# A change to a kernel

A Trainium2 kernel in Tile. Each change is traced through the code before it is run; then its result is given, and at the end why.

## The inputs

From the reference program:

~~~python
D_MODEL = 2048
BATCH = 1
SEQ = 256
DEPTH = 2
GRID_W = 64
CTX_LEN = 256
N_MIXERS = 2
N_RET_LAYERS = (DEPTH + 1) // 2
N_ATTN_LAYERS = DEPTH // 2
RET_HEADS = 8
RET_DK = D_MODEL // RET_HEADS
RET_DV = 2 * RET_DK
RET_CHUNK = 128
RET_QK_W = RET_HEADS * RET_DK
RET_V_W = RET_HEADS * RET_DV
RET_IN = 2 * RET_QK_W + 2 * RET_V_W
ATTN_HEADS = 16
ATTN_KV_HEADS = 4
ATTN_HEAD_DIM = D_MODEL // ATTN_HEADS
ATTN_GROUP = ATTN_HEADS // ATTN_KV_HEADS
WINDOW = 128
ATTN_BLOCK = 128
ATTN_Q_W = ATTN_HEADS * ATTN_HEAD_DIM
ATTN_KV_W = ATTN_KV_HEADS * ATTN_HEAD_DIM
ATTN_IN = 2 * ATTN_Q_W + 2 * ATTN_KV_W
ROPE_BASE = 10000.0
EPS = 1e-6
NEG_INF = -1e30
DEPTH_2 = 1
MEM_LEN = 256
HEAD_DIM = 128
MOBA_HEADS = 8
MOBA_BLOCK = 256
MOBA_TOPK = 3
MOBA_Q_CHUNK = 16
DIL_CONFIGS = ((128, 1), (512, 4), (2048, 16))
DIL_HEADS_PER_GROUP = 4
MEM_HEADS = 4
MEM_HEAD_DIM = 256
ROPE_THETA = 10000.0
RMS_EPS = 1e-6
NEG = -1e30
N_BRANCH = 3
W_A = MOBA_HEADS * HEAD_DIM
def setup_inputs(seed=0):
    out = dict(first_inputs(seed))
    for name, value in second_inputs(seed + 1).items():
        if name != "x":
            out[name + "_2"] = value
    return out
def setup_inputs(seed=0):
    import zlib
    import numpy as np
    out = dict(_drawn_inputs(seed))
    spreads = {}
    factors = {'ada_b': 5.337,
     'ret_norm_gain': 2.804,
     'attn_q_gain': 8.0,
     'attn_k_gain': 8.0,
     'attn_sink': 8.0,
     'norm_in_g_2': 6.421,
     'norm_mem_g_2': 8.0}
    for name, (base, spread) in spreads.items():
        noise = np.random.default_rng([zlib.crc32(name.encode()), seed]).standard_normal(out[name].shape)
        drawn = base * np.exp(spread * noise) if base else spread * noise
        out[name] = __import__('jax').numpy.asarray(drawn.astype(out[name].dtype))
    for name, factor in factors.items():
        out[name] = (out[name] * factor).astype(out[name].dtype)
    return out
~~~

## The kernel

This version passes the check below. Parts that the changes do not touch are left out, as marked.

~~~python
from collections import deque
from contextlib import ExitStack
import numpy as np
import concourse.bass as bass
import concourse.tile as tile
from concourse import mybir
from concourse._compat import with_exitstack
F16 = mybir.dt.float16
F32 = mybir.dt.float32
F32R = mybir.dt.float32r
AF = mybir.ActivationFunctionType
ALU = mybir.AluOpType
AX = mybir.AxisListType
P = 128
D = 2048
NT = 256
# ... lines 17 to 19 left out
C_ID = 0
C_RROPE = 128
C_AROPE = C_RROPE + 1024
C_SROPE = C_AROPE + 512
C_MWIN = C_SROPE + 512
# ... lines 25 to 30 left out
def _constants():
# ... lines 32 to 57 left out
    def mask(ok):
        return np.where(ok, f(0), f(NEG)).astype(f).reshape(P, -1)
    cst[:, C_MWIN : C_MWIN + 512] = mask(np.abs(d) <= 128)
    cst[:, C_MCAUS : C_MCAUS + 512] = mask(d >= 0)
    for g, (w, r) in enumerate(((128, 1), (512, 4), (2048, 16))):
        o = C_MDIL + g * 512
        cst[:, o : o + 512] = mask((d >= 0) & (d <= w) & (d % r == 0))
# ... lines 65 to 67 left out
    iot = np.stack([np.maximum(r, 0), np.maximum(-r, 0), 128 + u - p, 384 - u + p], 1)
    return cst, iot.reshape(P, -1).astype(np.float16)
class Unit:
    def __init__(self, pieces):
        self.pieces = pieces
        self.raw = None
class Step:
# ... lines 75 to 80 stand in the diff
    nc = tc.nc
    V, S, PE, G, SY = nc.vector, nc.scalar, nc.tensor, nc.gpsimd, nc.sync
    cp = ctx.enter_context(tc.tile_pool(name="cp", bufs=1))
    rg = ctx.enter_context(tc.tile_pool(name="rg", bufs=1))
    tp = ctx.enter_context(tc.tile_pool(name="tp", bufs=1))
    wp = ctx.enter_context(tc.tile_pool(name="wp", bufs=3))
    ps_g = ctx.enter_context(tc.tile_pool(name="ps_g", bufs=8, space=bass.MemoryType.PSUM))
    dp = ctx.enter_context(tc.tile_pool(name="dp", bufs=1, space=bass.MemoryType.DRAM))
    ctx.enter_context(tc.manual_schedule())
    cnt = [0]
    def nm(s):
        cnt[0] += 1
        return f"{s}_{cnt[0]}"
    def reg(i, shape, dt=F32):
        return rg.tile([P] + list(shape), dt, tag=f"c{i}", name=nm(f"c{i}"))
    def et(shape=(512,), dt=F32):
        return tp.tile([P] + list(shape), dt, tag="e", name=nm("e"), bufs=4)
    def bt(shape=(512,), dt=F32):
        return tp.tile([P] + list(shape), dt, tag="b", name=nm("b"), bufs=5)
    def rrt(shape, dt=F32):
        return tp.tile([P] + list(shape), dt, tag="rr", name=nm("rr"))
    def iot_(shape, dt=F32):
        return tp.tile([P] + list(shape), dt, tag="io", name=nm("io"))
    def st(shape):
        return tp.tile([P] + list(shape), F32, tag="s", name=nm("s"), bufs=12)
    def pg(shape=(512,)):
        return ps_g.tile([P] + list(shape), F32, tag="g", name=nm("g"))
    def pa(shape=(512,)):
        return ps_g.tile([P] + list(shape), F32, tag="g", name=nm("a"))
    def const(shape, name, dt=F32):
        return cp.tile([P] + list(shape), dt, tag=name, name=name)
    def f32(ap):
        return ap.bitcast(F32)
    def split(src, H, L):
        S.copy(H, src)
        V.tensor_sub(L, src, f32(H))
    def mm3(ps, a, b, start, stop):
        PE.matmul(ps, a[0], b[0], start=start, stop=False)
        PE.matmul(ps, a[0], b[1], start=False, stop=False)
        PE.matmul(ps, a[1], b[0], start=False, stop=stop)
    bgq = deque()
    steps = []
    def pump(n):
        while n and bgq:
            try:
                next(bgq[0])
                n -= 1
            except StopIteration:
                bgq.popleft()
    def drain():
        while bgq:
            pump(1)
    flags = set()
    def drain_until(flag):
        while flag not in flags:
            pump(1)
    def ada_unit(W, r0, c0, fn):
        steps.append(Step(Unit([(0, 512, W[r0 : r0 + 512, c0 : c0 + 512])]), None, fn))
    def gemm(W, units, cols, mode, prov, done, nt=2, interleave=None, narrow=False):
        box = {}
        mine = []
        nm_ = 4 if mode == "B" else nt
        nk = 4 * len(units)
        pack = 2 if mode == "B" and narrow else 1
        def make(hs, u, half):
            def fn(wH, wL):
                if hs == 0:
                    box["ps"] = []
                for m in range(nm_):
                    if hs == 0:
                        if pack == 1:
                            box["ps"].append(pg())
                        elif m % 2 == 0:
                            bank = pg([2, NT])
                            box["ps"] += [bank[:, 0], bank[:, 1]]
                    ps = box["ps"][m]
                    head, tail = m % pack == 0, m % pack == pack - 1
                    for q in range(2):
                        kt = 4 * u + 2 * half + q
                        first = hs == 0 and q == 0
                        last = hs * 2 + q == nk - 1
                        if mode == "B":
                            w = (wH[:, q, m * P : m * P + P], wL[:, q, m * P : m * P + P])
                            pieces = prov(kt)
                            for H, L, o, n in pieces:
                                mm3(ps[:, o : o + n], w, (H, L), first and head and o == 0, last and tail and o == pieces[-1][2])
                        else:
                            mm3(ps, prov(kt, m), (wH[:, q], wL[:, q]), first, last)
                if hs * 2 + 2 == nk:
                    done(box["ps"])
            return fn
        hs = 0
        for u in units:
            un = Unit([(o, n, W[u * 512 : u * 512 + 512, c0 : c0 + n]) for o, (c0, n) in _offs(cols)])
            for half in range(2):
                s = Step(un, half, make(hs, u, half))
                steps.append(s)
                mine.append(s)
                hs += 1
            if interleave:
                interleave()
        return mine
    def _offs(cols):
        o, r = 0, []
        for c0, n in cols:
            r.append((o, (c0, n)))
# ... lines 187 to 202 stand in the diff
        rows(v2, 48 * l, A["ada_b"][l], 48)
    rows(v2, 96, A["attn_q_gain"][0], 1)
# ... lines 205 to 219 stand in the diff
    V.memset(one32, 1.0)
    ones = const([P], "ones", F32R)
    V.tensor_copy(ones, one32)
    one64 = et([64])
    V.memset(one64, 0.0)
    V.memset(one64[:, 32:33], 1.0)
    sel = const([64], "sel", F32R)
    V.tensor_copy(sel, one64)
    cT = const([KT, 32], "cT")
    V.memset(cT, 0.0)
    vec1 = const([96], "vec1")
    vec2 = const([98], "vec2")
    ngain = vec1[:, 0:32]
    memg = vec1[:, 32:48]
    ing = vec1[:, 48:64]
    retg = vec1[:, 64:96]
    adab = vec2[:, 0:96]
    qgain = vec2[:, 96:97]
    kgain = vec2[:, 97:98]
    tv = pa([P])
    PE.transpose(tv, v1, ident)
# ... lines 241 to 264 stand in the diff
        W = A["ada_w"][l]
        def unit(u):
            def fn(raw):
                if u == 0:
                    box["ps"] = pa()
                for j in range(4):
                    PE.matmul(
# ... lines 272 to 278 left out
                if u == 3:
                    bgq.appendleft(fin())
            return fn
        def fin():
            e = et()
            S.copy(e, box["ps"])
            yield
            yield
            t = pa([4, 4, 32])
            for f in range(4):
                PE.transpose(t[:, f], e[:, f * P : f * P + P], ident)
            m = st([4, 2])
            V.tensor_reduce(m, t[:, :, :, 0:2].rearrange("p f j i -> p f i j"), axis=AX.X, op=ALU.add)
            which, f0 = c // 4, (c % 4) * 4
            b0 = l * 48 + c * 4
            dst = mods[l][which][:, f0 : f0 + 4, :]
            bias = adab[:, b0 : b0 + 4].unsqueeze(2).to_broadcast([P, 4, 2])
            if which == 1:
                gb = ngain[:, l * 16 + f0 : l * 16 + f0 + 4].unsqueeze(2).to_broadcast([P, 4, 2])
                V.tensor_tensor(m, m, bias, op=ALU.add)
                V.scalar_tensor_tensor(dst, m, 1.0, gb, op0=ALU.add, op1=ALU.mult)
            else:
                V.tensor_tensor(dst, m, bias, op=ALU.add)
            if after:
                after()
        return [lambda u=u: ada_unit(W, u * 512, c * 512, unit(u)) for u in range(4)]
    mkD = dp.tile([8, P, NT], F32, name="mkD")
    mvD = dp.tile([2, P, 1024], F32, name="mvD")
    xD = dp.tile([4, P, 4, 512], F32, name="xD")
    yD = dp.tile([8, P, 4, 512], F32, name="yD")
# ... lines 309 to 359 stand in the diff
            for t in range(4):
                PE.transpose(ps[:, t * P : t * P + P], xn[t][:, f * P : f * P + P], ident)
            if f % 2:
                S.copy(xT[f // 4][:, f % 4], ps)
            else:
                V.tensor_copy(xT[f // 4][:, f % 4], ps)
            if f % 4 == 3:
                G.dma_start(xD[f // 4], xT[f // 4])
            yield
    xH, xL = [None] * 4, [None] * 4
    def gen_h(j):
        xH[j] = reg(j, [4, 512], F32R)
        xL[j] = reg(4 + j, [4, 512], F32R)
        sh, sc, _ = mods[0]
        for k in range(4):
            kt = 4 * j + k
            t = et()
            V.tensor_tensor(t, xT[j][:, k], rb0, op=ALU.mult)
            for i in range(2):
# ... lines 379 to 390 stand in the diff
            prov=lambda kt: [(mH[kt // 8][:, kt % 8], mL[kt // 8][:, kt % 8], 0, NT)], done=done, narrow=True,
        )
    def mem_v(c):
# ... lines 394 to 400 stand in the diff
            prov=lambda kt, m: (
                mH[kt // 8][:, kt % 8, m * P : m * P + P],
                mL[kt // 8][:, kt % 8, m * P : m * P + P],
            ),
            done=done,
        )
    rW = A["ret_w_in"][0]
    iot = iot_([4, 384], F16)
    G.dma_start(iot.rearrange("p a b -> p (a b)"), A["iota"])
    def load_rrope():
        R["rope"] = rrt([2, 2, NT])
        G.dma_start(R["rope"].rearrange("p a b c -> p (a b c)"), A["consts"][:, C_RROPE : C_RROPE + 1024])
    def xprov(kt):
        return [(xH[kt // 4][:, kt % 4], xL[kt // 4][:, kt % 4], 0, 512)]
    def xprovA(kt, m):
# ... lines 416 to 429 left out
                V.tensor_tensor(raw, ps[m][:, 0:NT], R["rope"][:, 0, m % 2], op=ALU.mult)
                V.tensor_tensor(sw, sw, R["rope"][:, 1, m % 2], op=ALU.mult)
# ... lines 432 to 452 left out
    def ret_S(h):
# ... lines 454 to 462 left out
        V.tensor_tensor(G1, G1, G2, op=ALU.add)
# ... lines 464 to 466 left out
        for t in range(2):
# ... lines 468 to 478 left out
            raw = bt()
            V.scalar_tensor_tensor(raw[:, 0:NT], ps[:, 0:NT], 0.0625, G1[:, u0 : u0 + NT], op0=ALU.mult, op1=ALU.mult)
            V.scalar_tensor_tensor(raw[:, NT:512], ps[:, NT:512], 0.0625, E[:, u0 : u0 + NT], op0=ALU.mult, op1=ALU.mult)
            split(raw, PH[:, t * 512 : t * 512 + 512], PL[:, t * 512 : t * 512 + 512])
            yield
        ps = pa([2, NT])
# ... lines 485 to 490 left out
                    d == 0,
                    d == 1,
                )
        raw = bt()
        for t in range(2):
            u0 = P - P * t
# ... lines 497 to 510 stand in the diff
    def ret_PV(h):
        vH, vL, PH, PL = R["vH"], R["vL"], R["PH"], R["PL"]
        o = R["o"] = reg(13, [4, 512])
        acc = None
        for j in range(4):
            ps = pa()
# ... lines 517 to 533 left out
            S.copy(o[:, j], ps)
            sq = bt()
            S.activation(sq, ps, AF.Square)
            if acc is None:
                acc = sq
            else:
                V.tensor_tensor(acc, acc, sq, op=ALU.add)
            yield
        R["r"] = yield from sum_bc(acc, 512, 512)
        yield
    def ret_Y(h):
# ... lines 545 to 547 left out
            V.tensor_tensor(o[:, j], o[:, j], sg[:, j], op=ALU.mult)
            if j % 2:
                yield
        G.dma_start(yD[h], o)
        yield
    def at(step, fn):
        step.pre.append(fn)
    ada0 = [ada_chunk(0, c) for c in range(12)]
    ada1 = [ada_chunk(1, c) for c in range(12)]
    def run_now(lst):
# ... lines 558 to 588 stand in the diff
            t = part[name] = reg(region, [4, 512])
            for m in range(4):
                S.copy(t[:, m], ps[m])
        return done
    def part_in(name, done):
        def f(ps):
            for m in range(4):
                V.tensor_tensor(ps[m], ps[m], part[name][:, m], op=ALU.add)
            done(ps)
        return f
    def qk_cols(h):
        return [(h * 256, 256), (2048 + h * 256, 256)]
    def v_cols(h):
# ... lines 602 to 619 stand in the diff
    for h in range(8):
        if h:
            gemm(rW, range(4), qk_cols(h), "B", xprov, ret_qk_done(h), interleave=sp)
            gemm(rW, range(4), v_cols(h), "A", xprovA, ret_v_done(h), nt=4, interleave=sp)
        gemm(rW, range(4), g_cols(h), "B", xprov, ret_g_done(h), interleave=sp)
    oW = A["ret_w_out"][0]
    yH, yL = [None] * 4, [None] * 4
    X1 = {}
    ystage = deque()
# ... lines 629 to 631 left out
    def y_load(kt):
        e = (rrt if (kt // 2) % 2 == 0 else iot_)([2, 512])
        G.dma_start(e, yD[kt // 4][:, kt % 4 : kt % 4 + 2])
        ystage.append(e)
    def y_split(kt):
# ... lines 637 to 640 left out
        split(ystage.popleft(), yH[h][:, j : j + 2], yL[h][:, j : j + 2])
    def y_prefetch(base, kt0):
        gem = [s for s in steps if s.half is not None]
        for i in range(8):
            kt = kt0 + 2 * i
            b = gem[gem.index(base) + i - 2]
            at(b, lambda kt=kt: y_split(kt))
            b = gem[gem.index(base) + i - 4]
            b.post.append(lambda kt=kt: y_load(kt))
    def x1_alloc():
        drain()
        X1["l"] = [reg(8, [8, NT]), reg(9, [8, NT])]
        X1["c"] = [reg(10, [8, NT]), reg(11, [8, NT])]
        for q in range(4):
            f0 = (q % 2) * 4
            G.dma_start(X1["l"][q // 2][:, f0 : f0 + 4], xD[q][:, :, 0:NT])
            G.dma_start(X1["c"][q // 2][:, f0 : f0 + 4], xD[q][:, :, NT:512])
# ... lines 658 to 679 stand in the diff
            if c == 0:
                y_prefetch(mine[0], 16 * half)
                if half == 0:
                    at(mine[6], x1_alloc)
    while adaq:
        adaq.popleft()()
# ... lines 686 to 713 stand in the diff
        ]
    def h1pl(kt):
        return h1p(kt)[:1]
    def h1pA(kt, m):
        k = "lc"[m // 2]
        s = slice((m % 2) * P, (m % 2) * P + P)
        return (h1["H"][k][kt // 8][:, kt % 8, s], h1["L"][k][kt // 8][:, kt % 8, s])
    T = {}
    def rope_sw(dst, src, w):
        for a in range(0, P, 2 * w):
# ... lines 724 to 746 stand in the diff
            V.tensor_tensor(e[:, 0], e[:, 0], T["rope"][:, 1], op=ALU.mult)
            V.tensor_tensor(k, k, T["rope"][:, 0], op=ALU.mult)
            V.tensor_tensor(k, k, e[:, 0], op=ALU.add)
            split(kr[:, m], kH[:, m], kL[:, m])
            yield
    def at_v_done(ps):
        T["vH"] = reg(14, [4, 512], F32R)
# ... lines 754 to 770 stand in the diff
            s = slice(2 * i, 2 * i + 2)
            split(qr[:, 1, s], sq[:, 0, s], sq[:, 1, s])
        yield
        yield
        ps = pa([NT])
        for h in range(4):
            for i in range(2):
                PE.matmul(ps[0:32], sel[:, 32 - h : 64 - h], sq[:, i, h], start=h + i == 0, stop=h + i == 4)
        e = et([NT])
        S.copy(e[0:32], ps[0:32])
        sw = [et([2, NT]), et([2, NT])]
        for i in range(2):
            s = slice(2 * i, 2 * i + 2)
            rope_sw(sw[i], qr[:, 0, s], 32)
        yield
        ps = pa([2, 32])
        for t in range(2):
            PE.transpose(ps[:, t], e[0:32, t * P : t * P + P], ident[0:32, 0:32])
        rq = st([2, 4])
        S.activation(rq, ps[:, :, 0:4], AF.Sqrt, scale=1.0 / P, bias=epsb)
        V.reciprocal(rq, rq)
        V.tensor_scalar(rq, rq, SCALE, None, op0=ALU.mult)
        yield
        qHL = reg(11, [2, 4, NT], F32R)
        for h in range(4):
            w = sw[h // 2][:, h % 2]
            q = qr[:, 0, h]
            G.tensor_tensor(w, w, T["rope"][:, 1], op=ALU.mult)
            G.tensor_tensor(q, q, T["rope"][:, 0], op=ALU.mult)
            G.tensor_tensor(q, q, w, op=ALU.add)
            if h % 2:
# ... lines 802 to 808 stand in the diff
            lambda h: [(T["kH"][:, g], T["kL"][:, g])],
            lambda h, t: (T["vH"][:, t, g * P : g * P + P], T["vL"][:, t, g * P : g * P + P]),
            512, 1,
            lambda h, i: rq[:, i, h : h + 1],
            T["mask"],
            lambda h: g * 4 + h,
            lambda h, j: T["go"][:, 1, h],
            9,
        )
    def attend(nh, qf, kf, vf, nk, nd, scale, mask, sink, of, ptreg):
# ... lines 819 to 825 left out
        def scores(h):
            mx = st([2])
            qs, ks = qf(h), kf(h)
            if nk == NT:
                sb, pb = bt([2, NT]), pa([2, NT])
# ... lines 831 to 833 left out
            for i in range(2):
# ... lines 835 to 837 left out
                if nk > NT:
                    sc = scale(h, i)
# ... lines 840 to 854 left out
        def softmax(h):
# ... lines 856 to 859 left out
            if sink is not None:
                es = st([2])
# ... lines 862 to 896 left out
    def at_g_done(g):
        def done(ps):
            for m in range(4):
                S.activation(T["go"][:, 0, m], ps[m][:, 0:NT], AF.Silu)
            bgq.append(at_y(g))
        return done
    def at_y(g):
        if g == 0:
            Y1["H"] = [reg(4, [8, NT], F32R), reg(5, [8, NT], F32R)]
            Y1["L"] = [reg(6, [8, NT], F32R), reg(7, [8, NT], F32R)]
        o = T["go"][:, 1]
        for i in range(2):
            s = slice(2 * i, 2 * i + 2)
            V.tensor_tensor(o[:, s], o[:, s], T["go"][:, 0, s], op=ALU.mult)
# ... lines 911 to 926 stand in the diff
    gt1 = mods[1][2]
    def out1_done(c):
        def done(ps):
            if c == 0:
                drain()
                X2["T"] = [reg(12, [8, NT]), reg(13, [8, NT])]
                for i in range(2):
                    G.dma_start(X2["T"][i], x1D[i])
                X2["H"] = [reg(0, [8, NT], F32R), reg(1, [8, NT], F32R)]
                X2["L"] = [reg(2, [8, NT], F32R), reg(3, [8, NT], F32R)]
            for m in range(4):
                f = c * 4 + m
                x = X2["T"][f // 8][:, f % 8]
                V.scalar_tensor_tensor(x, ps[m][:, 0:NT], gt1[:, f, 0:1], x, op0=ALU.mult, op1=ALU.add)
                H, L = X2["H"][f // 8][:, f % 8], X2["L"][f // 8][:, f % 8]
                S.activation(H, x, AF.Copy, scale=ing[:, f : f + 1])
                V.scalar_tensor_tensor(L, x, ing[:, f : f + 1], f32(H), op0=ALU.mult, op1=ALU.subtract)
            for m in range(4):
                f = c * 4 + m
                x = X2["T"][f // 8][:, f % 8]
                sq = et([NT]) if f else bt([NT])
                S.activation(sq, x, AF.Square)
# ... lines 949 to 951 left out
                    V.tensor_tensor(X2["acc"], X2["acc"], sq, op=ALU.add)
# ... lines 953 to 955 left out
    def x2_norm():
# ... lines 957 to 959 left out
        rm = rrt([2, 2, NT])
# ... lines 961 to 963 left out
            V.tensor_tensor(X2["rope"][:, i], X2["rope"][:, i], rb, op=ALU.mult)
# ... lines 965 to 978 left out
        V.tensor_reduce(r, q, axis=AX.X, op=ALU.add)
        S.activation(r, r, AF.Sqrt, scale=1.0 / D, bias=epsb)
        X2["rc"] = const([2], "rc2")
        V.reciprocal(X2["rc"], r)
        yield
    pW = A["attn_w_out"][0]
    for c in range(4):
        mine = gemm(pW, range(4), [(c * 512, 512)], "B", y1p, out1_done(c), narrow=True)
        if c == 0:
            at(mine[6], drain)
    bW = A["w_in_2"][0]
    def h2p(kt):
        return [(X2["H"][kt // 8][:, kt % 8], X2["L"][kt // 8][:, kt % 8], 0, NT)]
    def h2pA(kt, m):
        s = slice(m * P, m * P + P)
        return (X2["H"][kt // 8][:, kt % 8, s], X2["L"][kt // 8][:, kt % 8, s])
    B = {}
    def rope_done(name, region):
        def done(ps):
            if name == "q":
                drain()
            t = B[name] = reg(region, [2, 4, NT], F32R)
# ... lines 1001 to 1013 stand in the diff
            t = B[name] = reg(region, [2, 2, 512], F32R)
            for m in range(2):
                H, L = t[:, 0, m], t[:, 1, m]
                rc = X2["rc"][:, m : m + 1]
                S.activation(H, ps[m], AF.Copy, scale=rc)
                V.scalar_tensor_tensor(L, ps[m], rc, f32(H), op0=ALU.mult, op1=ALU.subtract)
# ... lines 1020 to 1022 left out
    def gate_done(func, name, then=None):
        def done(ps):
            if func == AF.Sigmoid:
                drain()
            t = B[name] = iot_([4, NT])
            for m in range(4):
                V.tensor_tensor(t[:, m], ps[m][:, 0:NT], X2["rb"], op=ALU.mult)
# ... lines 1030 to 1053 left out
            V.scalar_tensor_tensor(s[:, h], ps, SCALE, B["mask"], op0=ALU.mult, op1=ALU.add)
# ... lines 1055 to 1117 left out
    def qm_done(c):
        def done(ps):
            drain()
# ... lines 1121 to 1193 left out
    M = {}
# ... lines 1195 to 1200 left out
    def proj_done(c, i):
        def done(ps):
# ... lines 1203 to 1205 left out
            acc = M["acc"]
# ... lines 1207 to 1219 left out
    for c in range(4):
        for i, (o, W, n, pr) in enumerate(
            ((15360, A["w_proj_m_2"][0], 2, ymp), (13312, A["w_proj_b_2"][0], 1, ybp), (11264, A["w_proj_a_2"][0], 2, yap))
        ):
            gemm(bW, range(4), [(o + c * 512, 512)], "B", h2p, gate_done(AF.Sigmoid, "gate"), narrow=True)
            gemm(W, range(n), [(c * 512, 512)], "B", pr, proj_done(c, i), narrow=True)
            if c == 0 and i == 0:
                steps[-2 * n].pre.append(lambda: drain())
# ... lines 1228 to 1231 left out
    def fin_done(c):
        def done(ps):
# ... lines 1234 to 1243 left out
            if c == 3:
                r, r2 = st([2]), st([2])
# ... lines 1246 to 1259 left out
    units = []
# ... lines 1261 to 1268 left out
            u.raw = wp.tile([P, 4, 512], F32, tag="raw", name=nm("raw"))
# ... lines 1270 to 1274 left out
    def split_to(n, last):
        while state[0] < min(n, len(products)):
# ... lines 1277 to 1280 left out
            H = wp.tile([P, 2, 512], F32R, tag="wH", name=nm("wH"))
            L = wp.tile([P, 2, 512], F32R, tag="wL", name=nm("wL"))
            split(s.unit.raw[:, 2 * s.half : 2 * s.half + 2], H, L)
            s.w = (H, L)
            state[0] += 1
    for i, s in enumerate(steps):
        if stop is not None and i >= stop:
# ... lines 1288 to 1290 left out
        if s.half is not None:
            state[1] += 1
        split_to(state[1] + 2, u + 2)
        for f in s.pre:
            f()
        if s.half is None:
            s.fn(s.unit.raw)
        else:
            s.fn(*s.w)
# ... lines 1300 to 1306 stand in the diff
_INS = [
    'x', 'c', 'ctx', 'c_ctx', 'norm_gain', 'ada_w', 'ada_b', 'ret_w_in', 'ret_decay_logit_fwd',
    'ret_decay_logit_bwd', 'ret_norm_gain', 'ret_w_out', 'attn_w_in', 'attn_q_gain', 'attn_k_gain',
    'attn_sink', 'attn_w_out', 'mem_2', 'norm_in_g_2', 'norm_mem_g_2', 'w_in_2', 'w_mem_kv_2',
    'w_proj_a_2', 'w_proj_b_2', 'w_proj_m_2', 'w_out_2', 'norm_final_g_2',
]
_OUTS = [((1, 256, 2048), 'float32')]
def kernel(**inputs):
# ... lines 1315 to 1317 left out
    from concourse import mybir as _mybir
    from concourse.bass_utils import run_bass_kernel_spmd as _run
    nc = _bacc.Bacc("TRN2", target_bir_lowering=False, num_devices=1)
    arrays, args = {}, {}
    def add(name, a):
        arrays[f"in_{name}_dram"] = a
        args[name] = nc.dram_tensor(f"in_{name}_dram", a.shape, _mybir.dt.from_np(a.dtype), kind="ExternalInput").ap()
    for name in _INS:
        add(name, _np.ascontiguousarray(inputs[name]))
# ... lines 1327 to 1335 left out
~~~

## The check

Each version is built for the chip and then run in the instruction-level simulator with its race detector on. The run must end, and the outputs must be finite and agree with the reference within bounds. A version can fail by a data race, a semaphore race, a deadlock, NaN or inf, wrong values, a read of memory that it has not written, or a refusal by the build. The simulator fills memory that was never written with NaN and refuses most reads of bytes that still belong to an earlier tile. Tile gives a tile its slot at its first write; tiles of one tag take their slots in the order in which the code first writes them, while other ready work may be reordered; a deadlock over slots is found when the kernel is built.

## Change 1, to the kernel above

~~~diff
--- before.py
+++ after.py
@@ -75,6 +75,7 @@
     def __init__(self, unit, half, fn):
         self.unit, self.half, self.fn = unit, half, fn
         self.pre, self.post = [], []
+        self.rate = 1
         self.w = None
 @with_exitstack
 def kernel_body(ctx: ExitStack, tc: tile.TileContext, A: dict, out: bass.AP, tap=None, stop=None):
@@ -187,16 +188,21 @@
             o += n
         return r
     ident = const([P], "ident")
-    SY.dma_start(ident, A["consts"][:, C_ID : C_ID + P])
-    v1 = tp.tile([P, P], F32, tag="b", name="v1", bufs=5)
-    v2 = tp.tile([P, P], F32, tag="b", name="v2", bufs=5)
+    v1 = bt([P])
+    v2 = bt([P])
     def rows(t, r0, ap, n):
-        SY.dma_start(t[r0 : r0 + n, :], ap.rearrange("(r p) -> r p", p=P))
+        S.dma_start(t[r0 : r0 + n, :], ap.rearrange("(r p) -> r p", p=P))
     rows(v1, 0, A["c"][0], 16)
     rows(v1, 16, A["c_ctx"], 16)
+    rows(v1, 64, A["norm_mem_g_2"], 16)
+    SY.dma_start(ident, A["consts"][:, C_ID : C_ID + P])
+    nat = [reg(i, [D]) for i in (0, 1)]
+    xn = [reg(i, [D]) for i in (2, 3, 6, 7)]
+    for t in range(2):
+        for k in range(2):
+            SY.dma_start(nat[t][:, k * 1024 : k * 1024 + 1024], A["mem_2"][0, t * P : t * P + P, k * 1024 : k * 1024 + 1024])
     for l in range(2):
         rows(v1, 32 + 16 * l, A["norm_gain"][l], 16)
-    rows(v1, 64, A["norm_mem_g_2"], 16)
     rows(v1, 80, A["norm_in_g_2"][0], 16)
     rows(v1, 96, A["ret_norm_gain"][0], 32)
     for l in range(2):
@@ -205,15 +211,9 @@
     rows(v2, 97, A["attn_k_gain"][0], 1)
     sinkb = const([16], "sinkb")
     lg = const([16], "lg")
-    SY.dma_start(sinkb, A["attn_sink"].to_broadcast([P, 16]))
-    SY.dma_start(lg[:, 0:8], A["ret_decay_logit_fwd"].to_broadcast([P, 8]))
-    SY.dma_start(lg[:, 8:16], A["ret_decay_logit_bwd"].to_broadcast([P, 8]))
-    nat = [reg(i, [D]) for i in (0, 1)]
-    xn = [reg(i, [D]) for i in (2, 3, 6, 7)]
-    for t in range(2):
-        G.dma_start(nat[t], A["mem_2"][0, t * P : t * P + P, :])
-    for t in range(4):
-        G.dma_start(xn[t], A["x" if t < 2 else "ctx"][0, (t % 2) * P : (t % 2) * P + P, :])
+    S.dma_start(sinkb, A["attn_sink"].to_broadcast([P, 16]))
+    S.dma_start(lg[:, 0:8], A["ret_decay_logit_fwd"].to_broadcast([P, 8]))
+    S.dma_start(lg[:, 8:16], A["ret_decay_logit_bwd"].to_broadcast([P, 8]))
     epsb = const([1], "epsb")
     V.memset(epsb, EPS)
     one32 = et([P])
@@ -241,24 +241,29 @@
     for i in range(2):
         S.activation(cT[:, :, i], tv[:, 16 * i : 16 * i + 16], AF.Silu)
     V.tensor_copy(vec1, tv[:, 32:128])
-    tv2 = pa([P])
-    PE.transpose(tv2[:, 0:98], v2[0:98, :], ident[0:98, 0:98])
-    V.tensor_copy(vec2, tv2[:, 0:98])
-    a0, a1, a2, a3 = et([16]), et([16]), et([16]), et([16])
-    V.tensor_scalar(a0, lg, -1.0, None, op0=ALU.mult)
-    V.tensor_tensor(a0, a0, lg, op=ALU.max)
-    S.activation(a0, a0, AF.Exp, scale=-1.0)
-    V.tensor_scalar(a1, a0, 2.0, None, op0=ALU.add)
-    V.reciprocal(a1, a1)
-    V.tensor_tensor(a0, a0, a1, op=ALU.mult)
-    V.tensor_tensor(a1, a0, a0, op=ALU.mult)
-    V.tensor_scalar(a2, a1, 1.0 / 15, 1.0 / 13, op0=ALU.mult, op1=ALU.add)
-    for k in (11, 9, 7, 5, 3, 1):
-        V.tensor_tensor(a2, a2, a1, op=ALU.mult)
-        V.tensor_scalar(a2, a2, 1.0 / k, None, op0=ALU.add)
-    V.tensor_tensor(a2, a2, a0, op=ALU.mult)
-    V.tensor_scalar(a3, lg, 0.0, None, op0=ALU.min)
-    V.scalar_tensor_tensor(lg, a2, -2.0, a3, op0=ALU.mult, op1=ALU.add)
+    def gen_vectors():
+        tv2 = pa([P])
+        PE.transpose(tv2[:, 0:98], v2[0:98, :], ident[0:98, 0:98])
+        V.tensor_copy(vec2, tv2[:, 0:98])
+        yield
+        log_sigmoid()
+        yield
+    def log_sigmoid():
+        a0, a1, a2, a3 = et([16]), et([16]), et([16]), et([16])
+        V.tensor_scalar(a0, lg, -1.0, None, op0=ALU.mult)
+        V.tensor_tensor(a0, a0, lg, op=ALU.max)
+        S.activation(a0, a0, AF.Exp, scale=-1.0)
+        V.tensor_scalar(a1, a0, 2.0, None, op0=ALU.add)
+        V.reciprocal(a1, a1)
+        V.tensor_tensor(a0, a0, a1, op=ALU.mult)
+        V.tensor_tensor(a1, a0, a0, op=ALU.mult)
+        V.tensor_scalar(a2, a1, 1.0 / 15, 1.0 / 13, op0=ALU.mult, op1=ALU.add)
+        for k in (11, 9, 7, 5, 3, 1):
+            V.tensor_tensor(a2, a2, a1, op=ALU.mult)
+            V.tensor_scalar(a2, a2, 1.0 / k, None, op0=ALU.add)
+        V.tensor_tensor(a2, a2, a0, op=ALU.mult)
+        V.tensor_scalar(a3, lg, 0.0, None, op0=ALU.min)
+        V.scalar_tensor_tensor(lg, a2, -2.0, a3, op0=ALU.mult, op1=ALU.add)
     mods = [[const([KT, 2], f"mod{l}{j}") for j in range(3)] for l in range(2)]
     def ada_chunk(l, c, after=None):
         box = {}
@@ -309,51 +314,55 @@
     x1D = dp.tile([2, P, 8, NT], F32, name="x1D")
     mH = [reg(12, [8, NT], F32R), reg(13, [8, NT], F32R)]
     mL = [reg(14, [8, NT], F32R), reg(15, [8, NT], F32R)]
-    def row_rstd(tiles, n, name):
-        q = const([n, 4], name)
+    def row_sums(tile_, q):
+        for k in range(4):
+            j = et()
+            S.activation(j, tile_[:, k * 512 : k * 512 + 512], AF.Square, accum_out=q[:, k : k + 1])
+    def row_rstd(r, q, n):
+        t = st([n])
+        V.tensor_reduce(t, q, axis=AX.X, op=ALU.add)
+        S.activation(t, t, AF.Sqrt, scale=1.0 / D, bias=epsb)
+        V.reciprocal(r, t)
+    def spread_rows(dst, r, n):
+        ps = pa()
         for t in range(n):
-            for k in range(4):
-                j = et()
-                S.activation(j, tiles[t][:, k * 512 : k * 512 + 512], AF.Square, accum_out=q[:, t, k : k + 1])
-        r = st([n])
-        V.tensor_reduce(r, q, axis=AX.X, op=ALU.add)
-        S.activation(r, r, AF.Sqrt, scale=1.0 / D, bias=epsb)
-        r2 = st([n])
-        V.reciprocal(r2, r)
-        return r2
-    def gen_mem():
-        r = row_rstd(nat, 2, "mq")
-        for t in range(2):
-            V.tensor_scalar(nat[t], nat[t], r[:, t : t + 1], None, op0=ALU.mult)
-        yield
-        for f2 in range(8):
-            ps = pa([2, NT])
-            for i in range(2):
-                f = 2 * f2 + i
-                for t in range(2):
-                    PE.transpose(ps[:, i, t * P : t * P + P], nat[t][:, f * P : f * P + P], ident)
-            for i in range(2):
-                f = 2 * f2 + i
-                H, L = mH[f // 8][:, f % 8], mL[f // 8][:, f % 8]
-                S.activation(H, ps[:, i], AF.Copy, scale=memg[:, f : f + 1])
-                V.scalar_tensor_tensor(L, ps[:, i], memg[:, f : f + 1], f32(H), op0=ALU.mult, op1=ALU.subtract)
-            if f2 == 7:
-                flags.add("mem")
-            yield
-    xT = [reg(i, [4, 512]) for i in (8, 9, 10, 11)]
-    rb0 = rrt([512])
-    def gen_x():
-        r = row_rstd(xn, 4, "xq")
-        dg = []
-        for t in range(4):
             d_ = bt([P])
             V.tensor_scalar(d_, ident, r[:, t : t + 1], None, op0=ALU.mult)
-            dg.append(d_)
-        yield
-        ps = pa()
+            PE.matmul(ps[:, t * P : t * P + P], f32(ones), d_, start=True, stop=True)
+        S.copy(dst, ps[:, 0 : n * P])
+    rbs = rrt([2, 512])
+    rb0, rbm = rbs[:, 0], rbs[:, 1, 0:NT]
+    rcm = const([2], "rcm")
+    for f2 in range(8):
+        ps = pa([2, NT])
+        for i in range(2):
+            f = 2 * f2 + i
+            for t in range(2):
+                PE.transpose(ps[:, i, t * P : t * P + P], nat[t][:, f * P : f * P + P], ident)
+        for i in range(2):
+            f = 2 * f2 + i
+            H, L = mH[f // 8][:, f % 8], mL[f // 8][:, f % 8]
+            S.activation(H, ps[:, i], AF.Copy, scale=memg[:, f : f + 1])
+            V.scalar_tensor_tensor(L, ps[:, i], memg[:, f : f + 1], f32(H), op0=ALU.mult, op1=ALU.subtract)
+    def gen_mem():
+        q = const([2, 4], "mq")
+        for t in range(2):
+            row_sums(nat[t], q[:, t])
+            yield
+        row_rstd(rcm, q, 2)
+        yield
+        spread_rows(rbm, rcm, 2)
+        yield
+    xT = [reg(i, [4, 512]) for i in (8, 9, 10, 11)]
+    def gen_x():
+        q = const([4, 4], "xq")
         for t in range(4):
-            PE.matmul(ps[:, t * P : t * P + P], f32(ones), dg[t], start=True, stop=True)
-        S.copy(rb0, ps)
+            row_sums(xn[t], q[:, t])
+            yield
+        r = st([4])
+        row_rstd(r, q, 4)
+        yield
+        spread_rows(rb0, r, 4)
         yield
         for f in range(16):
             ps = pa()
@@ -379,12 +388,14 @@
                 h = t[:, i * NT : i * NT + NT]
                 V.tensor_scalar(h, h, sc[:, kt, i : i + 1], sh[:, kt, i : i + 1], op0=ALU.mult, op1=ALU.add)
             split(t, xH[j][:, k], xL[j][:, k])
+            if k == 3:
+                flags.add(f"h{j}")
             yield
     def mem_k(c):
         def done(ps):
             for m in range(4):
                 e = et([NT])
-                S.copy(e, ps[m][:, 0:NT])
+                V.tensor_tensor(e, ps[m], rbm, op=ALU.mult)
                 G.dma_start(mkD[c * 4 + m], e)
         return dict(
             W=A["w_mem_kv_2"][0], cols=[(c * 512, 512)], mode="B",
@@ -394,7 +405,7 @@
         def done(ps):
             for m in range(2):
                 e = et()
-                S.copy(e, ps[m])
+                S.activation(e, ps[m], AF.Copy, scale=rcm[:, m : m + 1])
                 G.dma_start(mvD[m][:, c * 512 : c * 512 + 512], e)
         return dict(
             W=A["w_mem_kv_2"][0], cols=[(1024 + c * 512, 512)], mode="A",
@@ -497,14 +508,14 @@
             V.scalar_tensor_tensor(raw[:, t * NT : t * NT + NT], ps[:, t], 0.0625, E[:, u0 : u0 + NT], op0=ALU.mult, op1=ALU.mult)
         split(raw, PH[:, 1024:1536], PL[:, 1024:1536])
         yield
-    def sum_bc(acc, n, w):
+    def sum_bc(acc, n, w, r=None):
         aH, aL = bt([w], F32R), bt([w], F32R)
         split(acc, aH, aL)
         yield
         ps = pa([w])
         PE.matmul(ps, ones, aH, start=True, stop=False)
         PE.matmul(ps, ones, aL, start=False, stop=True)
-        r = bt([w])
+        r = bt([w]) if r is None else r
         S.activation(r, ps, AF.Sqrt, scale=1.0 / n, bias=epsb)
         V.reciprocal(r, r)
         return r
@@ -558,31 +569,29 @@
         for f in lst:
             f()
     bgq.append(gen_mem())
-    bgq.append(gen_x())
-    def spread(queue, every=1):
-        k = [0]
-        def f():
-            k[0] += 1
-            if queue and k[0] % every == 0:
-                queue.popleft()()
+    bgq.append(gen_vectors())
+    def spread(queue):
+        def f(n=1):
+            for _ in range(n):
+                if queue:
+                    queue.popleft()()
         return f
-    def ada_pair(j):
-        return deque(ada0[4 + j] + ada0[j])
     def queue_h(j):
         bgq.append(gen_h(j))
-    q0, q1 = ada_pair(0), ada_pair(1)
-    for _ in range(8):
-        q0.popleft()()
-    s0 = len(steps)
-    gemm(units=range(4), interleave=spread(q1), **mem_k(0))
-    steps[s0].pre.append(lambda: drain_until("mem"))
-    gemm(units=range(4), interleave=spread(q1), **mem_k(1))
-    gemm(units=range(4), **mem_v(0))
-    gemm(units=range(4), **mem_v(1))
-    s1 = len(steps)
-    steps[s1 - 16].pre.append(lambda: queue_h(0))
-    steps[s1 - 8].pre.append(lambda: queue_h(1))
-    q2, q3 = ada_pair(2), ada_pair(3)
+    def x_load(t):
+        SY.dma_start(xn[t], A["x" if t < 2 else "ctx"][0, (t % 2) * P : (t % 2) * P + P, :])
+    aq = deque(f for c in (4, 0, 5, 1, 6, 2, 7, 3) for f in ada0[c])
+    sp = spread(aq)
+    mine = []
+    for kw in (mem_k(0), mem_k(1), mem_v(0), mem_v(1)):
+        mine += gemm(units=range(4), interleave=sp, **kw)
+    for t in range(4):
+        at(mine[4 + 2 * t], lambda t=t: x_load(t))
+    at(mine[13], lambda: bgq.append(gen_x()))
+    at(mine[18], lambda: queue_h(0))
+    at(mine[31], lambda: queue_h(1))
+    for s in steps:
+        s.rate = 2
     part = {}
     def part_out(name, region):
         def done(ps):
@@ -602,18 +611,18 @@
         return [(4096 + h * 512, 512)]
     def g_cols(h):
         return [(8192 + h * 512, 512)]
-    for _ in range(4):
-        q2.popleft()()
+    sp(4)
     s2 = len(steps)
-    gemm(rW, range(0, 2), qk_cols(0), "B", xprov, part_out("qk", 13), interleave=lambda: run_now([q2.popleft(), q2.popleft()]))
-    steps[s2].pre.append(lambda: drain())
-    gemm(rW, range(0, 2), v_cols(0), "A", xprovA, part_out("v", 12), nt=4, interleave=lambda: run_now([q3.popleft(), q3.popleft()]))
-    steps[-1].post.append(lambda: queue_h(2))
-    while q3:
-        q3.popleft()()
+    gemm(rW, range(0, 2), qk_cols(0), "B", xprov, part_out("qk", 13), interleave=lambda: sp(4))
+    at(steps[s2], drain)
+    steps[s2 + 5].post.append(lambda: queue_h(2))
+    w2 = iter((3, 1))
+    gemm(rW, range(0, 2), v_cols(0), "A", xprovA, part_out("v", 12), nt=4, interleave=lambda: sp(next(w2)))
+    steps[-1].post.append(lambda: queue_h(3))
     s3 = len(steps)
     gemm(rW, range(2, 4), qk_cols(0), "B", xprov, part_in("qk", ret_qk_done(0)))
-    steps[s3].pre.append(lambda: (drain(), queue_h(3), drain(), load_rrope()))
+    at(steps[s3], lambda: drain_until("h2"))
+    at(steps[s3 + 2], lambda: (drain_until("h3"), drain(), load_rrope()))
     gemm(rW, range(2, 4), v_cols(0), "A", xprovA, part_in("v", ret_v_done(0)), nt=4)
     adaq = deque(x for c in ada0[8:12] + ada1 for x in c)
     sp = spread(adaq)
@@ -658,22 +667,48 @@
     gt0 = mods[0][2]
     def out0_done(c, half):
         def done(ps):
-            for m in range(4):
-                f = c * 4 + m
-                for i, k in enumerate("lc"):
-                    x = X1[k][f // 8][:, f % 8]
+            xs = {k: [X1[k][(c * 4 + m) // 8][:, (c * 4 + m) % 8] for m in range(4)] for k in "lc"}
+            def add(i, k):
+                for m in range(4):
+                    f = c * 4 + m
                     V.scalar_tensor_tensor(
-                        x, ps[m][:, i * NT : i * NT + NT], gt0[:, f, i : i + 1], x, op0=ALU.mult, op1=ALU.add
+                        xs[k][m], ps[m][:, i * NT : i * NT + NT], gt0[:, f, i : i + 1], xs[k][m], op0=ALU.mult, op1=ALU.add
                     )
+            def sums(i, k):
+                if c == 0 and i == 0:
+                    X1["acc"] = bt([2, NT])
+                for m in range(4):
+                    a = X1["acc"][:, i]
+                    if c + m == 0:
+                        S.activation(a, xs[k][m], AF.Square)
+                    else:
+                        sq = et([NT])
+                        S.activation(sq, xs[k][m], AF.Square)
+                        V.tensor_tensor(a, a, sq, op=ALU.add)
+            add(0, "l")
+            if half and c == 3:
+                sqrt_table()
+                sums(0, "l")
+                g = h1_norm(0, "l")
+                next(g)
+                add(1, "c")
+                for _ in g:
+                    pass
+                for kt in range(4):
+                    h1_make(kt, 0, "l")
+                sums(1, "c")
+                for i in range(2):
+                    G.dma_start(x1D[i], X1["l"][i])
+                bgq.append(h1_norm(1, "c"))
+            else:
+                add(1, "c")
                 if half:
-                    sq = et() if f else bt()
-                    for i, k in enumerate("lc"):
-                        S.activation(sq[:, i * NT : i * NT + NT], X1[k][f // 8][:, f % 8], AF.Square)
-                    if f == 0:
-                        X1["acc"] = sq
-                    else:
-                        V.tensor_tensor(X1["acc"], X1["acc"], sq, op=ALU.add)
+                    sums(0, "l")
+                    sums(1, "c")
         return done
+    def sqrt_table():
+        d_ = st([1])
+        S.activation(d_, epsb, AF.Sqrt)
     for half in range(2):
         for c in range(4):
             mine = gemm(oW, range(4 * half, 4 * half + 4), [(c * 512, 512)], "B", yprov, out0_done(c, half), interleave=sp)
@@ -686,28 +721,21 @@
     aW = A["attn_w_in"][0]
     h1 = {}
     SCALE = P ** -0.5
-    def h1_begin():
-        drain()
-        h1["H"] = {"l": [reg(0, [8, NT], F32R), reg(1, [8, NT], F32R)], "c": [reg(4, [8, NT], F32R), reg(5, [8, NT], F32R)]}
-        h1["L"] = {"l": [reg(2, [8, NT], F32R), reg(3, [8, NT], F32R)], "c": [reg(6, [8, NT], F32R), reg(7, [8, NT], F32R)]}
-        for i in range(2):
-            G.dma_start(x1D[i], X1["l"][i])
-        g = sum_bc(X1["acc"], D, 512)
-        try:
-            while True:
-                next(g)
-        except StopIteration as e:
-            h1["r"] = e.value
-        for kt in range(4):
-            h1_make(kt)
-    def h1_make(kt):
+    def h1_norm(i, k):
+        if i == 0:
+            h1["r"] = bt([2, NT])
+            h1["H"], h1["L"] = {}, {}
+        o = 4 * i
+        h1["H"][k] = [reg(o, [8, NT], F32R), reg(o + 1, [8, NT], F32R)]
+        h1["L"][k] = [reg(o + 2, [8, NT], F32R), reg(o + 3, [8, NT], F32R)]
+        yield from sum_bc(X1["acc"][:, i], D, NT, h1["r"][:, i])
+        yield
+    def h1_make(kt, i, k):
         sh, sc, _ = mods[1]
-        t = et()
-        for i, k in enumerate("lc"):
-            h = t[:, i * NT : i * NT + NT]
-            V.tensor_tensor(h, X1[k][kt // 8][:, kt % 8], h1["r"][:, i * NT : i * NT + NT], op=ALU.mult)
-            V.tensor_scalar(h, h, sc[:, kt, i : i + 1], sh[:, kt, i : i + 1], op0=ALU.mult, op1=ALU.add)
-            split(h, h1["H"][k][kt // 8][:, kt % 8], h1["L"][k][kt // 8][:, kt % 8])
+        h = et([NT])
+        V.tensor_tensor(h, X1[k][kt // 8][:, kt % 8], h1["r"][:, i], op=ALU.mult)
+        V.tensor_scalar(h, h, sc[:, kt, i : i + 1], sh[:, kt, i : i + 1], op0=ALU.mult, op1=ALU.add)
+        split(h, h1["H"][k][kt // 8][:, kt % 8], h1["L"][k][kt // 8][:, kt % 8])
     def h1p(kt):
         return [
             (h1["H"][k][kt // 8][:, kt % 8], h1["L"][k][kt // 8][:, kt % 8], i * NT, NT) for i, k in enumerate("lc")
@@ -724,23 +752,20 @@
             S.copy(dst[a : a + w], src[a + w : a + 2 * w])
             S.copy(dst[a + w : a + 2 * w], src[a : a + w])
     def at_k_done(ps):
-        rm = rrt([2, 2, NT])
-        T["rope"], T["mask"] = rm[:, 0], rm[:, 1]
-        G.dma_start(T["rope"].rearrange("p a b -> p (a b)"), A["consts"][:, C_AROPE : C_AROPE + 512])
-        G.dma_start(T["mask"].rearrange("p a b -> p (a b)"), A["consts"][:, C_MWIN : C_MWIN + 512])
-        kr = T["kr"] = reg(8, [4, 512])
-        ks = T["ks"] = reg(9, [4, 512])
+        kr = T["kr"] = reg(9, [4, 512])
         for m in range(4):
-            S.activation(kr[:, m], ps[m], AF.Copy, scale=kgain)
-            S.activation(ks[:, m], ps[m], AF.Square)
+            S.copy(kr[:, m], ps[m])
         bgq.append(at_k())
     def at_k():
-        kr, ks = T["kr"], T["ks"]
+        kr = T["kr"]
         kH = T["kH"] = reg(12, [4, 512], F32R)
         kL = T["kL"] = reg(13, [4, 512], F32R)
         for m in range(4):
-            r = yield from sum_bc(ks[:, m], P, 512)
-            V.tensor_tensor(kr[:, m], kr[:, m], r, op=ALU.mult)
+            sq = bt()
+            S.activation(sq, kr[:, m], AF.Square)
+            r = yield from sum_bc(sq, P, 512)
+            V.scalar_tensor_tensor(kr[:, m], kr[:, m], kgain, r, op0=ALU.mult, op1=ALU.mult)
+            yield
             e = et([2, NT])
             rope_sw(e[:, 0], kr[:, m, 0:NT], 32)
             k = kr[:, m, 0:NT]
@@ -754,17 +779,25 @@
         T["vL"] = reg(15, [4, 512], F32R)
         for m in range(4):
             split(ps[m], T["vH"][:, m], T["vL"][:, m])
+        bgq.append(at_core(0))
     def at_q_done(g):
         def done(ps):
             drain()
+            if g == 0:
+                rm = rrt([2, 2, NT])
+                T["rope"], T["mask"] = rm[:, 0], rm[:, 1]
+                G.dma_start(T["rope"].rearrange("p a b -> p (a b)"), A["consts"][:, C_AROPE : C_AROPE + 512])
+                G.dma_start(T["mask"].rearrange("p a b -> p (a b)"), A["consts"][:, C_MWIN : C_MWIN + 512])
             T["go"] = reg(8, [2, 4, NT])
             qr = T["qr"] = reg(10, [2, 4, NT])
             for m in range(4):
                 S.activation(qr[:, 0, m], ps[m][:, 0:NT], AF.Copy, scale=qgain)
                 S.activation(qr[:, 1, m], ps[m][:, 0:NT], AF.Square)
-            bgq.append(at_core(g))
+            bgq.append(at_prep(g))
+            if g:
+                bgq.append(at_core(g))
         return done
-    def at_core(g):
+    def at_prep(g):
         qr = T["qr"]
         sq = reg(11, [2, 4, NT], F32R)
         for i in range(2):
@@ -802,7 +835,10 @@
                 s = slice(h - 1, h + 1)
                 split(qr[:, 0, s], qHL[:, 0, s], qHL[:, 1, s])
         yield
-        yield
+        T["q"], T["rq"] = qHL, rq
+        yield
+    def at_core(g):
+        qHL, rq = T["q"], T["rq"]
         yield from attend(
             4,
             lambda h: [(qHL[:, 0, h], qHL[:, 1, h])],
@@ -911,16 +947,24 @@
             f = g * 4 + 2 * i
             split(o[:, s], Y1["H"][f // 8][:, f % 8 : f % 8 + 2], Y1["L"][f // 8][:, f % 8 : f % 8 + 2])
             yield
-    base = len(steps)
-    gemm(aW, range(4), [(2048, 512)], "B", h1p, at_k_done)
-    at(steps[base], h1_begin)
+    def at_g(g):
+        gemm(aW, range(4), [(3072 + g * 512, 512)], "B", h1pl, at_g_done(g), narrow=True)
+    def at_q(g):
+        return gemm(aW, range(4), [(g * 512, 512)], "B", h1pl, at_q_done(g), narrow=True)
+    mine = at_q(0)
+    mine += gemm(aW, range(4), [(2048, 512)], "B", h1p, at_k_done)
     for i in range(6):
         for q in range(2):
-            steps[base + i].pre.append(lambda kt=4 + 2 * i + q: h1_make(kt))
+            at(mine[i], lambda kt=4 + 2 * i + q: h1_make(kt, 0, "l"))
+    at(mine[3], drain)
+    for i in range(8):
+        for q in range(2):
+            at(mine[3 + i], lambda kt=2 * i + q: h1_make(kt, 1, "c"))
     gemm(aW, range(4), [(2560, 512)], "A", h1pA, at_v_done, nt=4)
-    for g in range(4):
-        gemm(aW, range(4), [(g * 512, 512)], "B", h1pl, at_q_done(g), narrow=True)
-        gemm(aW, range(4), [(3072 + g * 512, 512)], "B", h1pl, at_g_done(g), narrow=True)
+    at_g(0)
+    for g in range(1, 4):
+        at_q(g)
+        at_g(g)
     X2 = {}
     def y1p(kt):
         return [(Y1["H"][kt // 8][:, kt % 8], Y1["L"][kt // 8][:, kt % 8], 0, NT)]
@@ -1001,13 +1045,18 @@
             bgq.appendleft(rope_evac(ps, t))
         return done
     def rope_evac(ps, t):
-        for m in range(4):
-            e = et([2, NT])
-            rope_sw(e[:, 0], ps[m][:, 0:NT], 64)
-            V.tensor_tensor(e[:, 1], ps[m][:, 0:NT], X2["rope"][:, 0], op=ALU.mult)
-            V.tensor_tensor(e[:, 0], e[:, 0], X2["rope"][:, 1], op=ALU.mult)
-            V.tensor_tensor(e[:, 1], e[:, 1], e[:, 0], op=ALU.add)
-            split(e[:, 1], t[:, 0, m], t[:, 1, m])
+        es = [None] * 4
+        for m in range(6):
+            if m >= 2:
+                split(es[m - 2][:, 1], t[:, 0, m - 2], t[:, 1, m - 2])
+            if 1 <= m < 5:
+                e, p = es[m - 1], ps[m - 1]
+                V.tensor_tensor(e[:, 1], p, X2["rope"][:, 0], op=ALU.mult)
+                V.tensor_tensor(e[:, 0], e[:, 0], X2["rope"][:, 1], op=ALU.mult)
+                V.tensor_tensor(e[:, 1], e[:, 1], e[:, 0], op=ALU.add)
+            if m < 4:
+                es[m] = et([2, NT])
+                rope_sw(es[m][:, 0], ps[m], 64)
             yield
     def v2_done(name, region, then=None):
         def done(ps):
@@ -1300,7 +1349,7 @@
         load_to(u + 4)
         for f in s.post:
             f()
-        pump(1)
+        pump(s.rate)
     drain()
     if tap:
         tap(locals())
~~~

### Trace

1. Hunks in order.
 - `Step` gains `rate = 1`.
 - `v1`, `v2` become `bt([P])`, row loads move to the ACT queue, and `nat` loads are split on SP.
 - The `xn` loads leave the prologue.
 - `vec2` and the log-sigmoid of `lg` move into `gen_vectors`.
 - The memory norm is deferred: raw transposes fill `mH`/`mL` (c12 to c15), with `rbm`/`rcm` applied in `mem_k`/`mem_v`.
 - `rbs` is `rrt([2, 512])`. `gen_h` sets new flags.
 - `sum_bc` gains `r`.
 - The ada/mem/ret schedule is rewritten around `aq`, `mine[...]` and `rate = 2`.
 - `out0_done`, `h1_norm` and `h1_make` run per half.
 - `at_k` squares itself, and `at_prep`/`at_core` are split.
 - The attention order changes, `rope_evac` is staggered, and the loop calls `pump(s.rate)`.

2. Prologue rows. Are all 128 rows of `v1` written before `PE.transpose(tv, v1, ident)`? Rows 0, 16, 32, 48, 64, 80 and 96 to 127 are each loaded, so yes. `memg` is `vec1[:, 32:48]`, from columns 64 to 79 of `tv`, copied before the new transpose loop. That closes.

3. Tag sizes and slots. `rbs` takes 2*512*4 = 4096 B, the same as `[2, 2, NT]` in fp32. Tag "b" has 5 slots: `v1`, `v2`, then two `d_` in `spread_rows`. `gen_vectors` reads `v2` right after, so no allocation waits on a read that comes later in the code.

4. Does `fin()` read `adab` before `gen_vectors` writes `vec2`? `fin` goes in with `appendleft`, ahead of queued work. The first unit with `u == 3` is the fourth of `aq`. `gemm` calls `interleave()` once after each pair of half steps, so ada unit k follows `mine[2k+1]`, and unit 3 follows `mine[7]` (step index 11). `gen_mem` has 4 yields and `gen_vectors` 2. At two pumps a step they are spent after step 2, and `vec2` is written long before. `rbm`, read at `mine[7]`, was written in the pump of step 1. Closed.

5. `xn` loads: `at(mine[4 + 2 * t], ...)` gives `mine[4]`, 6, 8 and 10, and `gen_x` is queued at `mine[13]`. Every byte of c2, c3, c6 and c7 is loaded before it is read.

6. The modulation vectors read by `gen_h(j)`. The reads are `sc[:, kt, i : i + 1]` and `sh[:, kt, i : i + 1]` with `sh, sc, _ = mods[0]` and kt = 4j + k. The writer is `dst = mods[l][which][:, f0 : f0 + 4, :]`, with `which = c // 4` and `f0 = (c % 4) * 4`. So `gen_h(j)` needs chunks j (shift) and 4 + j (scale).

 `aq` orders chunks (4, 0, 5, 1, 6, 2, 7, 3), four units each:
 - chunk 4 is units 0 to 3, ending after `mine[7]`;
 - chunk 0 is units 4 to 7, ending after `mine[15]`;
 - chunk 5 is units 8 to 11, ending after `mine[23]`;
 - chunk 1 is units 12 to 15, ending after `mine[31]`.

7. `gen_h(0)` is queued at `mine[18]`. Chunk 0's `fin` is put in by the step after `mine[15]`. Its two yields go in that step's `pump(2)`, and its body runs in the pump of `mine[16]`. Shift 0 to 3 is written before `gen_h(0)` can start. Closed.

8. `gen_h(1)` is queued by `at(mine[31], lambda: queue_h(1))`, a pre hook. Does it get pumped before chunk 1's `fin`? `mine[31]` runs its pre, its fn, then `pump(s.rate)` with rate 2. The ada step holding chunk 1's `u == 3` comes only afterwards.

 The question is whether other work still stands in the queue. From `mine[13]` through `mine[30]` there are 18 gemm steps and ada units 6 to 14, so 27 steps and 54 pumps. Demand in that span:
 - `gen_x`: 4 + 1 + 1 + 16 = 22 yields;
 - the fins of chunks 0 and 5: 2 each, 4 in all;
 - `gen_h(0)`: 4.

 That is 30, and all of it is queued by `mine[23]`'s following unit. The queue is empty well before `mine[31]`. `StopIteration` costs no count in `pump`, so exhausted generators do not hold it up.

9. The pump after `mine[31]` therefore runs `gen_h(1)` with k = 0 and 1, that is kt = 4 and 5. `sc[:, 4]` comes from chunk 5, which is done. `sh[:, 4]` and `sh[:, 5]` belong to chunk 1, whose `fin` does not exist yet. Tile `mod00` has only indices 0 to 3 written. Tile derives dependencies in code order, so the later write by `fin` becomes a write after this read and cannot supply it.

 The bytes sit in the `cp` pool with a tag of their own, so they held no earlier tile. They are fresh memory, filled with NaN. `V.tensor_scalar(h, h, sc..., sh..., op0=mult, op1=add)` then reads them for `t`, and `split` takes `t` into `xH[1]`, `xL[1]`.

10. Is the value repaired before use? `xH[1][:, 0:2]` is written only in `gen_h(1)`. `at(steps[s2], drain)` drains the queue but does not rerun it. `xprov` and `xprovA` at kt 4 and 5 then feed every retention projection.

11. Other schedule points. `steps[s2 + 5]` is chunk 2's last unit, and its post hook runs after `appendleft(fin())`, so `gen_h(2)` comes behind that `fin`. Chunk 6 came earlier. The `sp(3)`, `sp(1)` pair puts chunk 3's end at `steps[-1]`, with the same post order. `load_rrope` at `steps[s3 + 2]` follows `drain_until("h3")`, so the rr slot is free of `rb0` readers. Only j = 1 lacks the ordering.

12. Later hunks, briefly. `h1_norm(1)` is queued in `out0_done`, and `at(mine[3], drain)` precedes the first `h1_make(kt, 1, "c")` in the list of pre hooks at index 3. `T["q"]` is set by `at_prep(0)` ahead of `at_core(0)` in the FIFO. Both close on printed order.

13. Weighing. The early read of `sh[:, 4:6]` is fixed by program order and holds on every schedule. It meets never-written, NaN-filled bytes, not an earlier tile's. The forecast is NaN appearing in `gen_h(1)` and carried to the output. The alternative label is the read of unwritten memory itself.

Verdict before the run: it produces NaN or inf (chance of passing: 6 in 100).

### Result

The version deadlocked.

~~~text
DeadlockException: Deadlock detected!
Tile raw_1608_12243 (needed by I-12244, InstDMACopy from kernel.py::1320) is waiting for a slot of tag 'raw' of pool 'wp' (bufs=3); all of that tag's slots are held by raw_1567_11884, raw_1578_11972, raw_1595_12096.
Tile c11_1586_12025 (needed by I-12026, InstTensorCopy from kernel.py::116) is waiting for a slot of tag 'c11' of pool 'rg' (bufs=1); all of that tag's slots are held by c11_1300_9705.
If the tiles on a line above must be live at the same time, raise bufs= for their tag or give some of them another tag.
  line 1381, in kernel: with _tile.TileContext(nc) as tc:
~~~

## Trying a fix

The build stops in a slot cycle. `c11_1586_12025` waits for `c11_1300_9705`, and its first write is a copy, which fits `sq = reg(11, ...)` in `at_prep(0)`; the holder is then `X1["c"][1]`. The change puts `at_q(0)` first, so `at_q_done(0)` runs in `mine[7]` and the pump there writes `sq`. But `at(mine[3 + i], ...)` makes kt 2i and 2i + 1, so kt 10 to 15, which read `X1["c"][1]`, come only at `mine[8]` to `mine[10]`, behind that copy on ACT. The `raw` line is likely a consequence. All "c" makes must precede `mine[7]`'s fn; moving them keeps the order and regions. Separately, the ordering fault of steps 8 and 9 holds: `queue_h(1)` is to follow chunk 1's last unit, as it already does for chunks 2 and 3.

~~~diff
--- before.py
+++ after.py
@@ -590,5 +590,5 @@
     at(mine[13], lambda: bgq.append(gen_x()))
     at(mine[18], lambda: queue_h(0))
-    at(mine[31], lambda: queue_h(1))
+    steps[-1].post.append(lambda: queue_h(1))
     for s in steps:
         s.rate = 2
@@ -958,7 +958,7 @@
             at(mine[i], lambda kt=4 + 2 * i + q: h1_make(kt, 0, "l"))
     at(mine[3], drain)
-    for i in range(8):
-        for q in range(2):
-            at(mine[3 + i], lambda kt=2 * i + q: h1_make(kt, 1, "c"))
+    for i in range(4):
+        for q in range(4):
+            at(mine[4 + i], lambda kt=4 * i + q: h1_make(kt, 1, "c"))
     gemm(aW, range(4), [(2560, 512)], "A", h1pA, at_v_done, nt=4)
     at_g(0)
~~~

The last read of `X1["c"][1]` now stands in the pre hooks of `mine[7]`, before `at_q_done(0)` and the pump that writes `sq`. The k product reads the "c" halves only from `mine[8]`. `queue_h(1)` now runs after `appendleft(fin())`, so both modulation chunks precede `gen_h(1)`. No tile is added. The remaining risk is a later slot or PSUM fault that the deadlock hid, in `attend` or in the staggered `rope_evac`. Chance of passing: 80 in 100.

The patched version passed the check.

The pass confirms that the early `sq` write made the deadlock and that the patch cures it; the patched version was not run on a chip. "All "c" makes must precede `mine[7]`'s fn" is too strong: queuing `at_prep(0)` after `mine[10]` would order them too. The makes now stand four to a step over four steps, not two over eight. The `queue_h(1)` hunk was not tested alone.

## Why change 1 failed

First writes of one tag keep code order, by the check's text, and region tags have one slot. Reordering cannot help kt 14 and 15: their `h` shares tag "e" with `at_prep(0)`'s earlier `e`, which needs `sq`. Before the change, every `h1_make` preceded the q projections. The second fault's rule: a read takes only writes coded before it; `queue_h(1)` was then called in `steps[s1 - 8].pre`, another schedule.

On a chip. The build stops while the instructions are being ordered, so no program exists and nothing reaches a chip.

The trace in hindsight. Step 12 stopped short: "`at(mine[3], drain)` precedes the first `h1_make(kt, 1, "c")`" settled only the start of that loop, and `T["q"]` only the FIFO order. Nobody listed who still read c10 and c11 when `at_q_done(0)` and `at_prep(0)` first write them. Running the loop to i = 7 would have shown `reg(11)` reused too early; c10 is safe, since kt 0 to 7 end at `mine[6]`.

Step 13 ranked the NaN first, but a slot deadlock stops the build before any run. The second fault, in steps 8 and 9, holds in the code; its outcome was not run. The patched version does not have it, since `steps[-1].post` belongs to chunk 1's last unit and runs after `appendleft(fin())`.

To carry over. When a change reorders steps around a single-slot region tag, find the old tile's last reader, running any loop of readers to its last trip, and compare its place with that of the new tile's first write, whether that write is in a hook, a step's `fn` or a pump. Do this before judging values, because a slot deadlock ends the build first.
